# A change to a kernel

A Trainium2 kernel in raw Bass. Each change is traced through the code before it is run; then its result is given, and at the end why.

## The inputs

From the reference program:

~~~python
D_MODEL = 1024
BATCH = 1
SEQ = 2048
DEPTH = 1
DEC_BATCH = 8
DEC_SEQ = 8
PAST_LEN = 4096
PAGE_SIZE = 128
N_HEADS = 8
HEAD_DIM = 64
N_KV_HEADS = 2
ATTN_WIDTH = N_HEADS * HEAD_DIM
KV_WIDTH = N_KV_HEADS * HEAD_DIM
IDX_HEADS = 8
IDX_DIM = 64
IDX_ROPE_DIM = 32
TOPK_MAX = 256
CONV_CH = D_MODEL - ATTN_WIDTH
CONV_W = 31
D_FF = 2816
FFN_CONV_W = 3
PLE_DIM = 256
ROPE_THETA = 10000.0
EPS = 1e-6
Q_BLOCK = 128
NEG = -1e30
IN_Q = ATTN_WIDTH
IN_K = IN_Q + KV_WIDTH
IN_V = IN_K + KV_WIDTH
IN_QI = IN_V + IDX_HEADS * IDX_DIM
IN_KI = IN_QI + IDX_DIM
IN_WI = IN_KI + IDX_HEADS
D_IN = IN_WI + 2 * CONV_CH
kernel_name = 'hymba_dsa_conformer_convffn_step'
~~~

The reference program's inputs, by name, type and shape:

~~~text
x_prompt: float32 [1, 2048, 1024]
x_sample: float32 [8, 8, 1024]
p_prompt: float32 [1, 1, 2048, 256]
p_sample: float32 [1, 8, 8, 256]
cache_k: float32 [1, 320, 128, 2, 64]
cache_v: float32 [1, 320, 128, 2, 64]
cache_idx_k: float32 [1, 320, 128, 64]
state_conv: float32 [1, 8, 30, 512]
state_ffn_conv: float32 [1, 8, 2, 5632]
page_table: int32 [8, 32]
g_mix: float32 [1, 1024]
w_in: float32 [1, 1024, 2376]
g_idx_k: float32 [1, 64]
b_idx_k: float32 [1, 64]
w_dw: float32 [1, 31, 512]
b_dw: float32 [1, 512]
g_conv_ln: float32 [1, 512]
b_conv_ln: float32 [1, 512]
w_out: float32 [1, 1024, 1024]
g_ffn: float32 [1, 1024]
w_up: float32 [1, 1024, 5632]
w_ffn_conv: float32 [1, 3, 5632]
b_ffn_conv: float32 [1, 5632]
w_down: float32 [1, 2816, 1024]
g_ple: float32 [1, 1024]
w_ple_gate: float32 [1, 1024, 1024]
w_ple: float32 [1, 256, 1024]
g_final: float32 [1024]
~~~

## The kernel

This version passes the check below. Parts that the changes do not touch are left out, as marked.

~~~python
from contextlib import ExitStack
import numpy as np
import concourse.bass as bass
from concourse import mybir
F32 = mybir.dt.float32
BF16 = mybir.dt.bfloat16
I32 = mybir.dt.int32
ALU = mybir.AluOpType
ACT = mybir.ActivationFunctionType
AX_X = mybir.AxisListType.X
P = 128
D = 1024
KT_D = D // P
SEQ = 2048
DEC_B = 8
DEC_T = 8
NS = DEC_B * DEC_T
# ... lines 18 to 20 left out
HEADS = 8
# ... lines 22 to 27 left out
TILE = 512
N_TILES = SEQ // TILE
ALL = SEQ + NS
TOPK = 256
# ... lines 32 to 42 left out
ES = PAST + NS
class Counts:
    def __init__(self, eng):
        self.eng, self.n, self.loops = eng, {}, []
    def now(self, sem, off=0):
        v = self.n.get(sem.name, 0) + off
        for i, per in self.loops:
            if sem.name in per:
                v = i * per[sem.name] + v
        return v
    def next(self, sem, k=1):
        self.n[sem.name] = self.n.get(sem.name, 0) + k
        return self.now(sem)
class Turns:
    def __init__(self, counts, turns, per):
        self.c, self.turns, self.per = counts, turns, {s.name: k for s, k in per.items()}
    def __enter__(self):
        self.ctx = self.c.eng.Fori(0, self.turns)
        i = self.ctx.__enter__()
        self.start = dict(self.c.n)
        self.c.loops.append((i, self.per))
        return i
    def __exit__(self, kind, exc, tb):
        self.c.loops.pop()
        if kind is None:
            for s in set(self.c.n) | set(self.per):
                grown = self.c.n.get(s, 0) - self.start.get(s, 0)
                assert grown == self.per.get(s, 0), (s, grown, self.per.get(s, 0))
                self.c.n[s] = self.start.get(s, 0) + grown * self.turns
        return self.ctx.__exit__(kind, exc, tb)
def build(nc, a, out):
    ctx = ExitStack()
    with ctx:
        def sb(name, shape, dt=F32):
            return ctx.enter_context(nc.sbuf_tensor(name, shape, dt))
        def sem(name):
            return ctx.enter_context(nc.semaphore(name))
        H = sb("residual", [P, KT_D, TILE])
        RING = sb("weight_ring", [P, 2, 2048])
# ... lines 82 to 90 left out
        PLEIN = sb("ple_in", [P, 2, TILE])
        CAR = sb("ffn_carry", [P, 2 * FT, 2])
        CARS = sb("ffn_carry_sample", [P, 2 * FT, DEC_B * 2])
        WI = sb("idx_head_w", [P, SEQ // P, HEADS])
        WIS = sb("idx_head_w_sample", [P, HEADS // 2])
        MM = sb("const_mats", [P, 6, P])
        NDIAG = sb("neg_diag", [P, P], BF16)
        SELB = sb("neg_select", [NS, 4, P], BF16)
        CM = sb("causal", [P, 4, TILE], BF16)
        CMS = sb("causal_sample", [NS, NS], BF16)
        WV = sb("w_v_wi", [P, KT_D, P + HEADS])
        WPLE = sb("w_ple", [P, 2, D])
# ... lines 103 to 109 left out
        TINY = sb("tiny", [P, 4])
        NMAX = sb("neg_max", [P, HEADS])
        RSUM = sb("row_sum", [P, HEADS])
        RINV = sb("row_inv", [P, HEADS])
# ... lines 114 to 117 left out
        def view(at, shape, dt=F32):
            n = int(np.prod(shape))
# ... lines 120 to 122 left out
            if len(shape) == 2:
                v = v.rearrange("p (x y) -> p x y", x=shape[0])
            if len(shape) == 3:
                v = v.rearrange("p (x y z) -> p x y z", x=shape[0], y=shape[1])
# ... lines 127 to 129 left out
        KT = view(8192, [SEQ])
        KIT = view(10240, [SEQ])
        V = view(12288, [SEQ // P, P])
        Q = view(U0, [4, TILE])
        QI = view(U0 + 2048, [4, TILE])
        QS = view(U0 + 4096, [2, 4, P])
        SC = view(U0 + 5120, [SEQ])
        R = view(U0 + 7168, [2, TILE])
        NF = view(U0 + 8192, [SEQ], BF16)
        PR = view(U0 + 9216, [2, SEQ])
        PT = view(U0 + 13312, [2, TILE])
# ... lines 141 to 144 left out
        XCs = view(0, [KT_D, NS])
        XNs = view(512, [KT_D, NS])
        Qs = view(1024, [4, NS])
        QIs = view(1280, [4, NS])
        KTs = view(1536, [NS])
        KITs = view(1600, [NS])
        Vs = view(1664, [1, P])
        L0 = 1792
        KIS = view(L0, [4, PAST])
# ... lines 154 to 157 left out
        SCs = view(S0, [ES])
        SAs = SCs
        QZ = view(S0 + ES, [4, 4, P])
        NFs = view(S0 + ES, [ES], BF16)
        QF = view(S0 + ES + 2080, [4, P])
        QB = view(S0 + ES + 2592, [DEC_B, 64])
        Rs = view(S0 + ES + 3104, [2, TILE])
        PTs = view(S0 + ES + 4128, [2, TILE])
        AFs = view(U0, [FT, NS])
        UBs = view(U0 + FT * TILE, [2 * DEC_B * (DEC_T + 2)])
        TCs = view(U0 + FT * TILE + 1028, [2, NS])
        SLs = view(U0 + FT * TILE + 2052, [NS])
        PS = ctx.enter_context(nc.psum_tensor("ps", [P, 8, 512], F32))
        PP = [PS[:, b, :] for b in range(4)]
        AUX = PS[:, 4, :]
        NRM = PS[:, 5, :]
        TOK = PS[:, 6, :]
        S4 = PS[:, 4:8, :].rearrange("p b n -> p (b n)")
# ... lines 176 to 190 left out
        rope_done = sem("rope_done")
        sig_full = sem("glu_sigmoid_ready")
        glu_done = sem("glu_ready")
        conv_step = sem("conv_step")
        cc_full = sem("conv_centred")
        cn_full = sem("conv_scaled")
        cs_full = sem("conv_output_ready")
        tok_full = sem("token_major_ready")
        tok_used = sem("token_major_copied")
        pair_free = sem("pair_banks_free")
        up_in = sem("up_rows_ready")
        up_conv = sem("up_convolved")
        up_silu = sem("up_silu_ready")
        up_act = sem("up_product_ready")
        gate_sig = sem("gate_sigmoid_ready")
        ple_full = sem("ple_in_psum")
        gate_done = sem("gate_added")
        y_full = sem("y_ready")
        y_out = sem("y_stored")
# ... lines 210 to 216 stand in the diff
        nf_full = sem("selection_ready")
        m_full = sem("row_max_ready")
        s_exp = sem("exp_ready")
        sum_full = sem("row_inverse_ready")
        p_full = sem("probs_scaled")
        tr_full = sem("transposes_ready")
        pt_full = sem("probs_t_ready")
        pt_used = sem("probs_t_used")
        o_used = sem("attention_out_copied")
        pt_load = sem("page_table_loaded")
        ki_full = sem("idx_pages_loaded")
        k_full = sem("k_pages_loaded")
        v_full = sem("v_pages_loaded")
        zero_full = sem("spread_zeroed")
        qz_full = sem("sample_queries_spread")
        sc_full = sem("sample_scores_ready")
        hi_full = sem("upper_half_ready")
        dve_step = sem("dve_step")
        act_step = sem("act_step")
# ... lines 236 to 240 left out
        class Tile:
            def __init__(self, g):
                self.g = g
                self.sample = s = g == N_TILES
                self.n = NS if s else TILE
# ... lines 246 to 248 left out
                self.cols = slice(self.c0, self.c0 + self.n)
                self.m = NS if s else P
                self.blocks = self.n // self.m
                self.nch = g + 1
                self.e = self.nch * TILE
                self.xn = XNs if s else XN
                self.xc = XCs if s else XC
                self.q = Qs if s else Q
                self.qi = QIs if s else QI
                self.kt = KTs if s else KT[:, self.cols]
# ... lines 259 to 272 left out
        mat = {n: MM[:, k, :] for k, n in enumerate(("ones", "swap64", "swap32", "mean64", "mean512", "ident"))}
        @block.sync
        def _(sp):
# ... lines 276 to 278 left out
            def fetch(src, width, uses):
                s = item[0] % 2
                if n.loops or item[0] >= 2:
                    sp.wait_ge(mm_done, n.now(mm_done))
# ... lines 283 to 285 left out
            def stream(src, first, count, width, uses, before):
# ... lines 287 to 296 left out
                with Turns(n, count // 2, {mm_done: 2 * uses}) as i:
# ... lines 298 to 302 left out
            def pages(dst, src, i, first, done):
                page = sp.value_load(PTAB[0:1, bass.ds(i + first, 1)], min_val=0, max_val=src.shape[0] - 1)
                sp.dma_start(dst[:, bass.ds(i * PAGE, PAGE)], src[page, :, :]).then_inc(done, 16)
            for t in tiles:
# ... lines 307 to 314 left out
                if t.sample:
                    for bp in range(4):
                        if bp == 0:
                            sp.wait_ge(nf_full, BLOCKS + 1)
                        else:
                            sp.wait_ge(o_used, BLOCKS + bp)
                        with sp.Fori(0, 2 * N_PAGES) as i:
                            page = sp.value_load(PTAB[0:1, bass.ds(i + bp * 2 * N_PAGES, 1)], min_val=0,
                                                 max_val=a["k_t"].shape[0] - 1)
                            for dst, src, done in ((KB, a["k_t"], k_full), (VB, a["v_pages"], v_full)):
                                sp.dma_start(dst.rearrange("p s k -> p (s k)")[:, bass.ds(i * PAGE, PAGE)],
# ... lines 326 to 330 left out
        def _(pl):
            n = Counts(pl)
            for dst, name in ((MM, "mats"), (NDIAG, "ndiag"), (SELB, "selb"), (CM, "cm"), (CMS, "cms"),
# ... lines 334 to 337 left out
            pl.memset(TINY[:, :], 0.0)
# ... lines 339 to 341 left out
            for t in tiles:
# ... lines 343 to 350 left out
                pl.wait_ge(rope_done, 10 * g + 2)
# ... lines 352 to 354 left out
                pl.wait_ge(tok_used, 4 * g + t.blocks)
                if t.sample:
                    pl.dma_start(out["v"][cols, :], Vs[0:NS, 0, :]).then_inc(io_out, 16)
                else:
                    pl.dma_start(out["v"][cols, :].rearrange("(b p) n -> p b n", p=P),
                                 V[:, 4 * g:4 * g + 4, :]).then_inc(io_out, 16)
# ... lines 361 to 380 left out
                pl.sem_inc(tile_done, 1)
        @block.tensor
        def _(pe):
            n = Counts(pe)
            item, sqs, aux, toks, su = [0], [0], [0], [0], [0]
            mm = nc.tensor.matmul
            AUXB = [PS[:, 4, :], PS[:, 7, :]]
            def sum_squares(t, matrix, count):
                for k in range(count):
                    pe.wait_ge(sq_full, n.next(sq_full))
                    mm(NRM[:, 0:t.n], mat[matrix], SQ[:, sqs[0] % 2, 0:t.n], start=k == 0, stop=k == count - 1)\
# ... lines 392 to 398 left out
            def pair(t, banks, src):
                s = weights()
                w = RING[:, s, :].rearrange("p (m k n) -> p m k n", m=2, k=KT_D)
                for m in range(2):
                    for k in range(KT_D):
                        ins = mm(banks[m][:, 0:t.n], w[:, m, k, :], src[:, k, 0:t.n], start=k == 0,
                                 stop=k == KT_D - 1)
                    ins.then_inc(mm_done, 1)
            def to_aux(t, ready, matrix, src):
                pe.wait_ge(ready, n.next(ready))
                pe.wait_ge(aux_free, n.next(aux_free))
                mm(AUXB[aux[0] % 2][:, 0:t.n], mat[matrix], src, start=True, stop=True).then_inc(aux_full, 1)
                aux[0] += 1
            def in_proj(t):
                pe.wait_ge(xn_full, n.next(xn_full))
                banks = [PP[0:2], PP[2:4]]
# ... lines 415 to 431 left out
                            to_aux(t, raw_full, "swap32", RAW[:, m, 0:t.n])
                for b in range(t.blocks):
                    if toks[0]:
                        pe.wait_ge(tok_used, toks[0])
                    for k in range(KT_D):
                        ins = mm(TOK[0:t.m, 0:P + HEADS], t.xn[:, k, b * P:b * P + t.m], WV[:, k, :],
                                 start=k == 0, stop=k == KT_D - 1)
                    ins.then_inc(tok_full, 1)
                    toks[0] += 1
                pe.wait_ge(conv_step, 4 * CONV_W * (t.g + 1))
                pe.wait_ge(aux_free, n.next(aux_free))
                for j in range(4):
                    ins = mm(AUXB[aux[0] % 2][:, 0:t.n], mat["mean512"], t.xc[:, 4 + j, 0:t.n], start=j == 0,
                             stop=j == 3)
                ins.then_inc(aux_full, 1)
                aux[0] += 1
                sum_squares(t, "mean512", 4)
            def attention(t):
# ... lines 450 to 462 stand in the diff
                            u = h * nch + c
                            if u >= 4:
                                pe.wait_ge(s_read, n.now(s_read, u - 3))
# ... lines 466 to 512 stand in the diff
                pe.wait_ge(qz_full, 1)
                pe.wait_ge(ki_full, 16 * DEC_B * N_PAGES)
                base = n.now(s_read)
                def bank(u):
                    if u >= 4:
                        pe.wait_ge(s_read, base + u - 3)
                    return PS[:, 4 + u % 4, :]
                u = 0
                for hp in range(4):
                    for c in range(8):
                        S = bank(u)
                        for s in range(4):
                            ins = mm(S, QZ[:, hp, s, :], KIS[:, s, c * TILE:(c + 1) * TILE], start=s == 0,
                                     stop=s == 3)
                        ins.then_inc(s_full, 1)
                        u += 1
                    mm(bank(u)[:, 0:NS], QF[0:64, hp, :], KITs[0:64, :], start=True, stop=True).then_inc(s_full, 1)
                    u += 1
                pe.wait_ge(nf_full, BLOCKS + 1)
                for bp in range(4):
                    pe.wait_ge(k_full, 32 * N_PAGES * (bp + 1))
                    for c in range(9):
                        w = TILE if c < 8 else NS
                        S = bank(u)
                        u += 1
                        for b in range(2):
                            keys = KB[:, b, c * TILE:(c + 1) * TILE] if c < 8 else KTs[:, 0:NS]
                            mm(S[64 * b:64 * b + 64, 0:w], QB[:, 2 * bp + b, :], keys, start=True, stop=False,
                               skip_group_check=True)
                        mm(S[:, 0:w], SELB[:, bp, :], NFs[0:NS, c * TILE:c * TILE + w], start=False, stop=True,
                           skip_group_check=True).then_inc(s_full, 1)
                    pe.wait_ge(p_full, n.next(p_full))
                    pe.wait_ge(v_full, 32 * N_PAGES * (bp + 1))
                    if bp:
                        pe.wait_ge(o_used, BLOCKS + bp)
                    for c in range(9):
                        k4, w = (4, P) if c < 8 else (1, NS)
                        pe.wait_ge(pt_full, n.next(pt_full))
                        for k in range(k4):
                            at = c * TILE + k * P
                            ins = nc.tensor.transpose(PP[c % 2][0:w, k * P:(k + 1) * P], SAs[:, at:at + w],
                                                      mat["ident"])
                        ins.then_inc(tr_full, 1)
                        pe.wait_ge(pt_full, n.now(pt_full, 2))
                        for b in range(2):
                            for k in range(k4):
                                lhs = VB[:, b, (4 * c + k) * P:(4 * c + k + 1) * P] if c < 8 else Vs[0:NS, 0, :]
                                ins = mm(PP[2 + b][:, 0:64], lhs,
                                         PTs[0:w, c % 2, k * P + 64 * b:k * P + 64 * b + 64],
                                         start=c == 0 and k == 0, stop=c == 8)
                        ins.then_inc(pt_used, 1)
                pe.wait_ge(o_used, BLOCKS + 4)
            def pairs(t, src, count):
                pe.wait_ge(pair_free, n.now(pair_free, 2))
                base = item[0]
                with Turns(n, count // 2, {pair_free: 2, w_full[0]: 16, w_full[1]: 16}):
                    for p in range(2):
                        pe.wait_ge(pair_free, n.next(pair_free))
                        pair(t, PP[2 * p:2 * p + 2], src)
                item[0] = base + count
            def down(t):
                pe.wait_ge(pair_free, n.now(pair_free, 2))
                pe.wait_ge(up_act, 1 + UP_PAIRS * (t.g + 1))
                base = item[0]
                with Turns(n, KT_D // 2, {pair_free: 2, w_full[0]: 32, w_full[1]: 32}):
                    for m in range(2):
                        pe.wait_ge(pair_free, n.next(pair_free))
                        for half in range(2):
                            s = weights()
                            for k in range(HALF_FT):
                                ins = mm(PP[m][:, 0:t.n], RING[:, s, k * P:(k + 1) * P],
                                         t.af[:, half * HALF_FT + k, 0:t.n], start=half == 0 and k == 0,
                                         stop=half == 1 and k == HALF_FT - 1)
                            ins.then_inc(mm_done, 1)
                item[0] = base + DOWN_HALVES
            def gate(t):
                pe.wait_ge(pair_free, n.now(pair_free, 2))
                pe.wait_ge(xn_full, n.next(xn_full))
                for j in range(GATE_PAIRS):
                    if j:
                        pe.wait_ge(gate_done, 8 * t.g + 2 * j)
                    pair(t, PP[0:2], t.xn)
                    for m in range(2):
                        for k in range(2):
                            at = (2 * j + m) * P
                            ins = mm(PP[2 + m][:, 0:t.n], WPLE[:, k, at:at + P], PLEIN[:, k, 0:t.n], start=k == 0,
                                     stop=k == 1)
                    ins.then_inc(ple_full, 1)
            pe.wait_ge(c_full, 16 * 12)
            n.next(pt_full, 0)
# ... lines 603 to 619 left out
        def _(ac):
            n = Counts(ac)
            sqs, aux, toks = [0], [0], [0]
            A = nc.scalar
            AUXB = [PS[:, 4, :], PS[:, 7, :]]
            ac.sem_inc(pair_free, 2)
            ac.sem_inc(up_act, 1)
            ac.sem_inc(pt_full, 2)
            ac.sem_inc(sq_free, 2)
            def step(ins):
                ins.then_inc(act_step, 1)
                ac.wait_ge(act_step, n.next(act_step))
            def squares(t, src, count, ready=None):
                for k in range(count):
# ... lines 634 to 636 left out
                    A.activation(SQ[:, sqs[0] % 2, 0:t.n], src[:, k, 0:t.n], ACT.Square).then_inc(sq_full, 1)
                    sqs[0] += 1
            def std(t, src, scale):
                A.activation(RS[:, 0:t.n], src[:, 0:t.n], ACT.Sqrt, bias=EPSC[:, 0:1], scale=scale)\
                    .then_inc(rs_full, 1)
            def norm(t):
                squares(t, H, KT_D)
                ac.wait_ge(sq_free, n.now(sq_free, 2))
                std(t, NRM, 1.0 / D)
            def in_proj(t):
                g, w = t.g, t.n
                for m in range(2):
                    ac.wait_ge(mm_done, t.mm0 + 1 + m)
                    A.copy(RAW[:, m, 0:w], PP[m][:, 0:w]).then_inc(raw_full, 1)
                ac.wait_ge(cen_full, g + 1)
                A.activation(T3[:, 0:w], RAW[:, 1, 0:w], ACT.Square).then_inc(var_in, 1)
                ac.wait_ge(aux_full, 13 * g + 3)
                std(t, AUXB[(13 * g + 2) % 2], 1.0)
                for p in range(1, 5):
                    for m in range(2):
                        ac.wait_ge(mm_done, t.mm0 + 2 * p + m + 1)
                        ac.wait_ge(rope_done, 10 * g + 2 * p + m - 1)
                        A.mul(RAW[:, m, 0:w], PP[2 * (p % 2) + m][:, 0:w], 0.125 if p <= 2 else 1.0)\
                            .then_inc(raw_full, 1)
                for j in range(4):
                    ac.wait_ge(mm_done, t.mm0 + 10 + 2 * j + 2)
                    if j < 2:
                        ac.wait_ge(rope_done, 10 * g + 9 + j)
                    else:
                        ac.wait_ge(glu_done, 4 * g + j - 1)
                    A.activation(SG[:, j % 2, 0:w], PP[2 * ((j + 1) % 2) + 1][:, 0:w], ACT.Sigmoid)\
                        .then_inc(sig_full, 1)
                for b in range(t.blocks):
                    toks[0] += 1
                    ac.wait_ge(tok_full, toks[0])
                    at = 0 if t.sample else 4 * g + b
                    A.mul(WI[0:t.m, at, :], TOK[0:t.m, P:P + HEADS], WI_SCALE)
                    A.copy(Vs[0:NS, 0, :] if t.sample else V[:, at, :], TOK[0:t.m, 0:P]).then_inc(tok_used, 1)
                squares(t, t.xc[:, 4:8, :], 4, cc_full)
                ac.wait_ge(sq_free, n.now(sq_free, 2))
                std(t, NRM, 1.0)
                for j in range(4):
                    ac.wait_ge(cn_full, n.next(cn_full))
                    A.activation(t.xc[:, 4 + j, 0:w], t.xc[:, 4 + j, 0:w], ACT.Silu, bias=DWB[:, 2, j:j + 1],
                                 scale=DWB[:, 1, j:j + 1]).then_inc(cs_full, 1)
# ... lines 682 to 714 stand in the diff
                for s in range(4):
                    for half in range(2):
                        b = s + 4 * half
                        for h in range(2):
                            A.copy(QZ[64 * half:64 * half + 64, :, s, 64 * h + 8 * b:64 * h + 8 * b + 8],
                                   QIs[64 * h:64 * h + 64, :, 8 * b:8 * b + 8])
                for h in range(2):
                    A.copy(QF[0:64, :, 64 * h:64 * h + 64], QIs[64 * h:64 * h + 64, :, :])
                    A.copy(WIS[64 * h:64 * h + 64, :], WI[0:64, 0, h:HEADS:2])
                for kv in range(2):
                    for j in range(4):
                        at = 32 * kv + 8 * j
                        last = A.copy(QB[64 * kv:64 * kv + 64, :, at:at + 8],
                                      Qs[64 * kv:64 * kv + 64, j, :].rearrange("p (b t) -> p b t", b=DEC_B))
                last.then_inc(qz_full, 1)
                for u in range(36):
                    w = NS if u % 9 == 8 else TILE
                    ac.wait_ge(s_full, n.next(s_full))
                    ac.wait_ge(r_used, n.next(r_used))
                    A.activation(Rs[:, u % 2, 0:w], PS[:, 4 + u % 4, 0:w], ACT.Relu).then_inc(s_read, 1)
                ac.wait_ge(sc_full, 1)
                A.copy(HI[0:NS, :], SCs[NS:P, :]).then_inc(hi_full, 1)
                for bp in range(4):
                    for c in range(9):
                        w = TILE if c < 8 else NS
                        ac.wait_ge(s_full, n.next(s_full))
                        A.copy(SAs[:, c * TILE:c * TILE + w], PS[:, 4 + (36 + 9 * bp + c) % 4, 0:w])\
                            .then_inc(s_read, 1)
                    ac.wait_ge(m_full, n.next(m_full))
                    A.activation(SAs, SAs, ACT.Exp, bias=NMAX[:, 0:1], scale=1.0, accum_out=RSUM[:, 0:1])\
                        .then_inc(s_exp, 1)
                    for c in range(9):
                        w, k = (P, TILE) if c < 8 else (NS, P)
                        ac.wait_ge(tr_full, n.next(tr_full))
                        ac.wait_ge(pt_used, n.next(pt_used))
                        A.copy(PTs[0:w, c % 2, 0:k], PP[c % 2][0:w, 0:k]).then_inc(pt_full, 1)
                    ac.wait_ge(pt_used, n.now(pt_used, 2))
                    for b in range(2):
                        for kv in range(2):
                            r = slice(64 * kv, 64 * kv + 64)
                            at = 8 * (2 * bp + b)
                            last = A.copy(XCs[r, 0:4, at:at + 8],
                                          PP[2 + b][r, 32 * kv:32 * kv + 32].rearrange("p (j q) -> p j q", j=4))
# ... lines 758 to 763 stand in the diff
                        for m in range(2):
                            f = i * 4 + (2 * p + m)
                            ac.wait_ge(mm_done, f + (t.mm0 + MM_P + MM_O + 1))
                            src = t.seqs(PP[2 * p + m][:, 0:t.n])
                            state = car[:, bass.ds(f, 1), :].rearrange("p o (b t) -> p (o b) t", b=t.b)
                            A.copy(t.ub(m)[:, :, 0:2], state).then_inc(act_step, 1)
                            A.copy(t.ub(m)[:, :, 2:2 + t.t], src)
                            A.activation(t.tc[:, m, 0:t.n], PP[2 * p + m][:, 0:t.n], ACT.Identity,
                                         bias=FCW[:, bass.ds(f, 1), 3], scale=FCW[:, bass.ds(f, 1), 2])\
                                .then_inc(up_in, 1)
                            ac.wait_ge(act_step, n.next(act_step))
                            A.copy(TINY[:, 3:4], TINY[:, 2:3])
                            ins = A.copy(state, src[:, :, t.t - 2:t.t])
                            if m:
                                ins.then_inc(pair_free, 1)
                        ac.wait_ge(up_conv, n.next(up_conv))
                        A.activation(t.sl[:, 0:t.n], t.tc[:, 0, 0:t.n], ACT.Silu).then_inc(up_silu, 1)
            def gate(t):
                for k in range(KT_D):
# ... lines 783 to 785 left out
                    A.activation(SG[:, k % 2, 0:t.n], PP[k % 2][:, 0:t.n], ACT.Sigmoid).then_inc(gate_sig, 1)
# ... lines 787 to 808 left out
        def _(ve):
            n = Counts(ve)
            aux, ropes = [0], [0]
            W = nc.vector
            AUXB = [PS[:, 4, :], PS[:, 7, :]]
            ve.sem_inc(aux_free, 2)
            ve.sem_inc(r_used, 2)
            ve.sem_inc(pt_used, 2)
            def step(ins):
                ins.then_inc(dve_step, 1)
                ve.wait_ge(dve_step, n.next(dve_step))
            def rstd(t):
                ve.wait_ge(rs_full, n.next(rs_full))
                step(W.reciprocal(RS[:, 0:t.n], RS[:, 0:t.n]))
            def norm(t, which):
                rstd(t)
                for k in range(KT_D):
                    ins = W.scalar_tensor_tensor(out=t.xn[:, k, 0:t.n], in0=H[:, k, 0:t.n],
                                                 scalar=GAIN[:, which, k:k + 1], in1=RS[:, 0:t.n], op0=ALU.mult,
                                                 op1=ALU.mult)
                return ins
# ... lines 830 to 833 left out
            def rope(t, raw, table, dst):
                w = t.n
                if ropes[0]:
                    ve.wait_ge(rope_done, ropes[0])
                ropes[0] += 1
                W.tensor_tensor(T1[:, 0:w], raw, ROPE[:, table, 0:w], ALU.mult)
                S = next_aux()
                W.tensor_tensor(T2[:, 0:w], S[:, 0:w], ROPE[:, table + 1, 0:w], ALU.mult).then_inc(aux_free, 1)
                n.next(aux_free)
                ve.wait_ge(aux_free, n.now(aux_free, 2))
                W.tensor_tensor(dst, T1[:, 0:w], T2[:, 0:w], ALU.add).then_inc(rope_done, 1)
            def in_proj(t):
                g, w = t.g, t.n
                if t.sample or g:
                    if not t.sample:
                        W.tensor_copy(GLU.rearrange("p (j t) -> p j t", j=4)[:, :, 0:CONV_W - 1],
# ... lines 850 to 853 left out
                S = next_aux()
                W.tensor_tensor(RAW[:, 1, 0:w], RAW[:, 1, 0:w], S[:, 0:w], ALU.subtract).then_inc(cen_full, 1)
# ... lines 856 to 859 left out
                W.reciprocal(RS[:, 0:w], RS[:, 0:w]).then_inc(aux_free, 1)
                n.next(aux_free)
                ve.wait_ge(aux_free, n.now(aux_free, 2))
                W.tensor_tensor(RAW[:, 1, 0:w], RAW[:, 1, 0:w], RS[:, 0:w], ALU.mult).then_inc(aux_free, 1)
                n.next(aux_free)
                ve.wait_ge(aux_free, n.now(aux_free, 2))
                W.tensor_scalar(RAW[:, 1, 0:w], RAW[:, 1, 0:w], IDXLN[:, 0:1], IDXLN[:, 1:2], ALU.mult, ALU.add)\
# ... lines 867 to 874 left out
                for j in range(4):
                    ve.wait_ge(sig_full, n.next(sig_full))
                    ve.wait_ge(mm_done, t.mm0 + 10 + 2 * j + 1)
                    W.tensor_tensor(t.glu(j)[:, :, CONV_W - 1:], t.seqs(PP[2 * ((j + 1) % 2)][:, 0:w]),
                                    t.seqs(SG[:, j % 2, 0:w]), ALU.mult).then_inc(glu_done, 1)
                ve.wait_ge(glu_done, 4 * (g + 1))
                for j in range(4):
                    W.tensor_scalar(t.seqs(t.xc[:, 4 + j, 0:w]), t.glu(j)[:, :, 0:t.t], DWW[:, j, 0:1],
                                    DWB[:, 0, j:j + 1], ALU.mult, ALU.add).then_inc(conv_step, 1)
                n.next(conv_step, 4)
                with Turns(n, CONV_W - 1, {conv_step: 4}) as tap:
                    for j in range(4):
                        ve.wait_ge(conv_step, n.next(conv_step) + (-4))
                        W.scalar_tensor_tensor(out=t.seqs(t.xc[:, 4 + j, 0:w]), in0=t.glu(j)[:, :, bass.ds(tap + 1, t.t)],
                                               scalar=DWW[:, j, bass.ds(tap + 1, 1)],
                                               in1=t.seqs(t.xc[:, 4 + j, 0:w]), op0=ALU.mult, op1=ALU.add)\
                            .then_inc(conv_step, 1)
                ve.wait_ge(conv_step, n.now(conv_step))
                S = next_aux()
                for j in range(4):
                    W.tensor_tensor(t.xc[:, 4 + j, 0:w], t.xc[:, 4 + j, 0:w], S[:, 0:w], ALU.subtract)\
                        .then_inc(cc_full, 1)
                ve.wait_ge(rs_full, n.next(rs_full))
                W.reciprocal(RS[:, 0:w], RS[:, 0:w]).then_inc(aux_free, 1)
                n.next(aux_free)
                ve.wait_ge(aux_free, n.now(aux_free, 2))
                for j in range(4):
                    W.tensor_tensor(t.xc[:, 4 + j, 0:w], t.xc[:, 4 + j, 0:w], RS[:, 0:w], ALU.mult)\
                        .then_inc(cn_full, 1)
            def accumulate(first, S, relu, weight, lag):
                ve.wait_ge(s_read, n.next(s_read))
                n.next(r_used)
                if first:
                    W.tensor_scalar(S, relu, weight, None, ALU.mult).then_inc(r_used, 1)
# ... lines 909 to 928 stand in the diff
                                       op0=ALU.is_lt, op1=ALU.max).then_inc(nf_full, 1)
# ... lines 930 to 956 stand in the diff
                    c, hp = u % 9, u // 9
                    w = TILE if c < 8 else NS
                    accumulate(hp == 0, SCs[:, c * TILE:c * TILE + w], Rs[:, u % 2, 0:w], WIS[:, hp:hp + 1], 9)
                ve.wait_ge(r_used, n.now(r_used, 2))
# ... lines 961 to 967 stand in the diff
                    ve.wait_ge(s_exp, n.next(s_exp))
                    W.reciprocal(RINV[:, 0:1], RSUM[:, 0:1]).then_inc(sum_full, 1)
                    ve.wait_ge(sum_full, n.next(sum_full))
                    W.tensor_scalar(SAs, SAs, RINV[:, 0:1], None, ALU.mult).then_inc(p_full, 1)
            def add_to_residual(t, count, mm_off, uses, bank):
                with Turns(n, count // 2, {}) as i:
                    for p in range(2):
                        for m in range(2):
                            k = i * 4 + (2 * p + m)
                            ve.wait_ge(mm_done, k + (t.mm0 + mm_off + 1))
                            h = H[:, bass.ds(k, 1), 0:t.n].rearrange("p o n -> p (o n)")
                            ins = W.tensor_tensor(h, h, PP[2 * p + m][:, 0:t.n], ALU.add)
                        ins.then_inc(pair_free, 1)
            def add_down(t):
                with Turns(n, KT_D // 2, {}) as i:
                    for m in range(2):
                        k = i * 2 + m
                        ve.wait_ge(mm_done, i * 4 + (t.mm0 + MM_P + MM_O + MM_UP + 2 * m + 2))
                        h = H[:, bass.ds(k, 1), 0:t.n].rearrange("p o n -> p (o n)")
                        W.tensor_tensor(h, h, PP[m][:, 0:t.n], ALU.add).then_inc(pair_free, 1)
            def up(t):
                w = t.n
                with Turns(n, UP_PAIRS, {up_in: 2, dve_step: 2, up_silu: 1}) as f:
                    for m in range(2):
# ... lines 992 to 994 left out
                        step(W.scalar_tensor_tensor(out=tc, in0=t.ub(m)[:, :, 1:1 + t.t],
                                                    scalar=FCW[:, bass.ds(k, 1), 1], in1=tc, op0=ALU.mult,
                                                    op1=ALU.add))
                        ins = W.scalar_tensor_tensor(out=tc, in0=t.ub(m)[:, :, 0:t.t],
                                                     scalar=FCW[:, bass.ds(k, 1), 0], in1=tc, op0=ALU.mult,
                                                     op1=ALU.add)
                    ins.then_inc(up_conv, 1)
                    ve.wait_ge(up_silu, n.next(up_silu))
                    W.tensor_tensor(t.af[:, bass.ds(f, 1), 0:w].rearrange("p o n -> p (o n)"), t.sl[:, 0:w],
                                    t.tc[:, 1, 0:w], ALU.mult).then_inc(up_act, 1)
            def gate(t):
                w = t.n
                for k in range(KT_D):
# ... lines 1008 to 1013 left out
                    step(W.tensor_tensor(prod, SG[:, k % 2, 0:w], PP[2 + k % 2][:, 0:w], ALU.mult))
                    W.tensor_tensor(H[:, k, 0:w], H[:, k, 0:w], prod, ALU.add).then_inc(gate_done, 1)
# ... lines 1016 to 1034 left out
def constants():
    pos = np.concatenate([np.arange(SEQ), np.tile(PAST + np.arange(DEC_T), DEC_B)]).astype(np.float32)
    d = np.arange(P) % HD
    def table(width):
# ... lines 1039 to 1041 left out
        turned = (d < width)[:, None]
        sign = np.where(d < half, np.float32(-1), np.float32(1))[:, None]
        return (np.where(turned, np.cos(ang), np.float32(1)).astype(np.float32),
                np.where(turned, np.sin(ang) * sign, np.float32(0)).astype(np.float32))
# ... lines 1046 to 1057 left out
    selb = np.zeros((NS, 4, P), np.float32)
# ... lines 1059 to 1064 left out
    r, c = np.arange(NS)[:, None], np.arange(NS)[None, :]
    cms = np.where((r // DEC_T == c // DEC_T) & (c % DEC_T <= r % DEC_T), 0.0, NEG).astype(f32)
    return {"rope": rope, "mats": mats, "ndiag": ndiag, "selb": selb, "cm": cm, "cms": cms}
def layout(x):
    def feat(v):
        v = np.asarray(v)
        return np.moveaxis(v.reshape(v.shape[:-1] + (-1, P)), -1, 0)
    def tokens(pr, sa):
        v = np.concatenate([pr.reshape(SEQ, -1), sa.reshape(NS, -1)], 0)
        return v.T.reshape(-1, P, ALL).transpose(1, 0, 2)
    def pairs(w, cols):
        v = w[:, cols.reshape(-1)].reshape(w.shape[0] // P, P, -1, 2, P)
        return v.transpose(2, 1, 3, 0, 4).reshape(-1, P, 2 * w.shape[0])
# ... lines 1078 to 1085 left out
    heads = np.concatenate([np.concatenate([64 * j + ar, 64 * (j + 4) + ar]) for j in range(4)])
    out_rows = np.concatenate([heads, 512 + np.arange(512)])
# ... lines 1088 to 1092 left out
    def unpair(v):
        v = v.reshape(v.shape[:-1] + (2, FT, P))
        v = np.moveaxis(v, -1, 0)
        return np.swapaxes(v, -1, -2).reshape(v.shape[:-2] + (2 * FT,))
# ... lines 1097 to 1120 left out
def kernel(**inputs):
# ... lines 1122 to 1125 left out
    for name, v in layout({k: np.asarray(v) for k, v in inputs.items()}).items():
        v = np.ascontiguousarray(v)
        arrays[f"in_{name}"] = v
        a[name] = nc.dram_tensor(f"in_{name}", v.shape, mybir.dt.from_np(v.dtype), kind="ExternalInput").ap()
    for name, shape in OUTS.items():
# ... lines 1131 to 1147 left out
~~~

## The check

Each version is built for the chip and then run in the instruction-level simulator with its race detector on. The run must end, and the outputs must be finite and agree with the reference within bounds. A version can fail by a data race, a semaphore race, a deadlock, NaN or inf, wrong values, a read of memory that it has not written, or a refusal by the build. The simulator fills memory that was never written with NaN and refuses most reads of bytes that still belong to an earlier tile.

## Change 1, to the kernel above

~~~diff
--- before.py
+++ after.py
@@ -210,7 +210,9 @@
         io_out = sem("stores")
         car_in = sem("ffn_state_loaded")
         tile_done = sem("tile_done")
-        qs_full = sem("queries_staged")
+        qs_full = sem("idx_queries_staged")
+        qh_full = sem("head_queries_staged")
+        carrier = sem("wait_carrier")
         s_full = sem("scores_in_psum")
         s_read = sem("scores_read")
         r_used = sem("relu_used")
@@ -450,13 +452,8 @@
                 nch = t.nch
                 units = nch * HEADS
                 depth = {1: 4, 2: 2, 3: 1, 4: 1}[nch]
-                pe.wait_ge(cn_full, 4 * (t.g + 1))
-                pe.wait_ge(tok_used, 4 * (t.g + 1))
-                with Turns(n, 4, {qs_full: 1, s_read: units, nf_full: 1, s_exp: HEADS, p_full: HEADS,
-                                  pt_full: units, o_used: 1}):
+                def index():
                     pe.wait_ge(qs_full, n.next(qs_full))
-                    if t.g:
-                        pe.wait_ge(s_exp, n.now(s_exp))
                     for h in range(HEADS):
                         r = slice(64 * (h % 2), 64 * (h % 2) + 64)
                         for c in range(nch):
@@ -466,47 +463,59 @@
                             mm(PS[:, 4 + u % 4, :], QS[r, 1, h // 2, :], KIT[r, c * TILE:(c + 1) * TILE],
                                start=True, stop=True).then_inc(s_full, 1)
                     n.next(s_read, units)
-                    pe.wait_ge(nf_full, n.next(nf_full))
-                    def scores(h):
-                        j, kv = h // 2, h % 2
-                        r = slice(64 * kv, 64 * kv + 64)
-                        if h >= depth:
-                            pe.wait_ge(s_exp, n.now(s_exp, h - depth + 1))
-                        for c in range(nch):
-                            S = PS[:, 4 + (h * nch % 4 if nch < 3 else 0) + c, :]
-                            mm(S, QS[r, 0, j, :], KT[r, c * TILE:(c + 1) * TILE], start=True, stop=False)
-                            ins = mm(S, NDIAG[:, :], NF[:, c * TILE:(c + 1) * TILE], start=False, stop=True)
-                        ins.then_inc(s_full, 1)
-                    def values(h):
-                        j, kv = h // 2, h % 2
-                        pe.wait_ge(p_full, n.next(p_full))
-                        O = PP[2][64 * kv:64 * kv + 64, j * P:(j + 1) * P]
-                        def turn(c):
-                            pe.wait_ge(pt_full, n.now(pt_full, h * nch + c + 1))
-                            for k in range(4):
-                                kc = 4 * c + k
-                                ins = nc.tensor.transpose(PP[(h * nch + c) % 2][:, k * P:(k + 1) * P],
-                                                          PR[:, h % 2, kc * P:(kc + 1) * P], mat["ident"])
-                            ins.then_inc(tr_full, 1)
-                        turn(0)
-                        for c in range(nch):
-                            if c + 1 < nch:
-                                turn(c + 1)
-                            u = h * nch + c
-                            pe.wait_ge(pt_full, n.now(pt_full, u + 3))
-                            for k in range(4):
-                                ins = mm(O, V[:, 4 * c + k, 64 * kv:64 * kv + 64], PT[:, u % 2, k * P:(k + 1) * P],
-                                         start=c == 0 and k == 0, stop=c == nch - 1 and k == 3)
-                            ins.then_inc(pt_used, 1)
+                def scores(h):
+                    j, kv = h // 2, h % 2
+                    r = slice(64 * kv, 64 * kv + 64)
+                    if h == 0:
+                        pe.wait_ge(nf_full, n.next(nf_full))
+                        pe.wait_ge(qh_full, n.next(qh_full))
+                        pe.wait_ge(s_read, n.now(s_read))
+                    if h >= depth:
+                        pe.wait_ge(s_exp, n.now(s_exp, h - depth + 1))
+                    for c in range(nch):
+                        S = PS[:, 4 + (h * nch % 4 if nch < 3 else 0) + c, :]
+                        mm(S, QS[r, 0, j, :], KT[r, c * TILE:(c + 1) * TILE], start=True, stop=False)
+                        ins = mm(S, NDIAG[:, :], NF[:, c * TILE:(c + 1) * TILE], start=False, stop=True)
+                    ins.then_inc(s_full, 1)
+                def values(h):
+                    j, kv = h // 2, h % 2
+                    pe.wait_ge(p_full, n.next(p_full))
+                    O = PP[2][64 * kv:64 * kv + 64, j * P:(j + 1) * P]
+                    def turn(c):
+                        pe.wait_ge(pt_full, n.now(pt_full, h * nch + c + 1))
+                        for k in range(4):
+                            kc = 4 * c + k
+                            ins = nc.tensor.transpose(PP[(h * nch + c) % 2][:, k * P:(k + 1) * P],
+                                                      PR[:, h % 2, kc * P:(kc + 1) * P], mat["ident"])
+                        ins.then_inc(tr_full, 1)
+                    turn(0)
+                    for c in range(nch):
+                        if c + 1 < nch:
+                            turn(c + 1)
+                        u = h * nch + c
+                        pe.wait_ge(pt_full, n.now(pt_full, u + 3))
+                        for k in range(4):
+                            ins = mm(O, V[:, 4 * c + k, 64 * kv:64 * kv + 64], PT[:, u % 2, k * P:(k + 1) * P],
+                                     start=c == 0 and k == 0, stop=c == nch - 1 and k == 3)
+                        ins.then_inc(pt_used, 1)
+                def heads():
+                    scores(0)
                     for h in range(HEADS):
-                        scores(h)
-                        if h:
-                            values(h - 1)
-                    values(HEADS - 1)
+                        if h + 1 < HEADS:
+                            scores(h + 1)
+                        values(h)
                     n.next(s_exp, HEADS)
                     n.next(pt_full, units)
-                    n.next(o_used)
-                    pe.wait_ge(o_used, n.now(o_used))
+                    pe.wait_ge(o_used, n.next(o_used))
+                pe.wait_ge(cn_full, 4 * (t.g + 1))
+                pe.wait_ge(tok_used, 4 * (t.g + 1))
+                index()
+                with Turns(n, 3, {qs_full: 1, qh_full: 1, s_read: units, nf_full: 1, s_exp: HEADS, p_full: HEADS,
+                                  pt_full: units, o_used: 1}):
+                    pe.wait_ge(s_read, n.now(s_read))
+                    index()
+                    heads()
+                heads()
             def sample_attention(t):
                 pe.wait_ge(cn_full, 4 * (t.g + 1))
                 pe.wait_ge(tok_used, 4 * t.g + 1)
@@ -682,33 +691,35 @@
             def attention(t):
                 nch = t.nch
                 units = nch * HEADS
-                ac.wait_ge(rope_done, 10 * (t.g + 1))
-                with Turns(n, 4, {s_full: units + HEADS, r_used: units, m_full: HEADS, tr_full: units,
-                                  pt_used: units}) as i:
-                    A.copy(QS[:, 1, :, :], QI[:, :, bass.ds(i * P, P)])
-                    A.copy(QS[:, 0, :, :], Q[:, :, bass.ds(i * P, P)]).then_inc(qs_full, 1)
+                def index(i):
+                    A.copy(QS[:, 1, :, :], QI[:, :, bass.ds(i * P, P)]).then_inc(qs_full, 1)
                     for u in range(units):
                         ac.wait_ge(s_full, n.next(s_full))
                         ac.wait_ge(r_used, n.next(r_used) + (1 if nch == 1 else 0))
                         A.activation(R[:, u % 2, :], PS[:, 4 + u % 4, :], ACT.Relu).then_inc(s_read, 1)
-                    def turned(h):
-                        for c in range(nch):
-                            u = h * nch + c
-                            ac.wait_ge(tr_full, n.next(tr_full))
-                            ac.wait_ge(pt_used, n.next(pt_used))
-                            A.copy(PT[:, u % 2, :], PP[u % 2][:, :]).then_inc(pt_full, 1)
+                def heads(i):
+                    A.copy(QS[:, 0, :, :], Q[:, :, bass.ds(i * P, P)]).then_inc(qh_full, 1)
                     for h in range(HEADS):
                         n.next(s_full)
                         ac.wait_ge(m_full, n.next(m_full))
                         S = PS[:, 4 + (h * nch % 4 if nch < 3 else 0):8, :].rearrange("p b n -> p (b n)")[:, 0:t.e]
                         A.activation(PR[:, h % 2, 0:t.e], S, ACT.Exp, bias=NMAX[:, h:h + 1], scale=1.0,
                                      accum_out=RSUM[:, h:h + 1]).then_inc(s_exp, 1)
-                        if h:
-                            turned(h - 1)
-                    turned(HEADS - 1)
+                        for c in range(nch):
+                            u = h * nch + c
+                            ac.wait_ge(tr_full, n.next(tr_full))
+                            ac.wait_ge(pt_used, n.next(pt_used))
+                            A.copy(PT[:, u % 2, :], PP[u % 2][:, :]).then_inc(pt_full, 1)
                     ac.wait_ge(pt_used, n.now(pt_used, 2))
                     A.copy(XC[:, 0:4, bass.ds(i * P, P)], PP[2].rearrange("p (j q) -> p j q", j=4))\
                         .then_inc(o_used, 1)
+                ac.wait_ge(rope_done, 10 * (t.g + 1))
+                index(0)
+                with Turns(n, 3, {s_full: units + HEADS, r_used: units, m_full: HEADS, tr_full: units,
+                                  pt_used: units}) as i:
+                    index(i + 1)
+                    heads(i)
+                heads(3)
             def sample_attention(t):
                 ac.wait_ge(zero_full, 1)
                 ac.wait_ge(rope_done, 10 * (t.g + 1))
@@ -758,6 +769,7 @@
                     last.then_inc(o_used, 1)
             def up(t):
                 car = CARS if t.sample else CAR
+                A.preload_act_table(ACT.Silu)
                 with Turns(n, UP_PAIRS // 2, {up_act: 2, up_conv: 2, act_step: 4}) as i:
                     for p in range(2):
                         ac.wait_ge(up_act, n.next(up_act))
@@ -909,20 +921,24 @@
                 else:
                     W.scalar_tensor_tensor(out=S, in0=relu, scalar=weight, in1=S, op0=ALU.mult, op1=ALU.add)\
                         .then_inc(r_used, 1)
-            def select(S, mask, last, nf):
+            ROUNDS = TOPK // 8
+            def mask_scores(S, mask, last):
+                ve.wait_ge(r_used, n.now(r_used, 2))
                 e = S.shape[-1]
-                ve.wait_ge(r_used, n.now(r_used, 2))
                 W.tensor_tensor(S[:, e - last:e], S[:, e - last:e], mask, ALU.add).then_inc(dve_step, 1)
                 n.next(dve_step)
+            def take_eights(S, rounds):
                 m8 = M8[0:S.shape[0], :]
-                with Turns(n, TOPK // 8, {dve_step: 2}):
+                with Turns(n, rounds, {dve_step: 2}):
                     ve.wait_ge(dve_step, n.now(dve_step))
-                    W.tensor_copy(TINY[:, 1:2], TINY[:, 0:1])
+                    ve.sem_inc(carrier, 1)
                     W.max(m8, S).then_inc(dve_step, 1)
                     ve.wait_ge(dve_step, n.next(dve_step))
-                    W.tensor_copy(TINY[:, 1:2], TINY[:, 0:1])
+                    ve.sem_inc(carrier, 1)
                     W.match_replace(S, m8, S, TAKEN).then_inc(dve_step, 1)
                     n.next(dve_step)
+            def not_selected(S, mask, last, nf):
+                e = S.shape[-1]
                 ve.wait_ge(dve_step, n.now(dve_step))
                 step(W.tensor_scalar(nf, S, TAKEN * 0.9, None, ALU.is_gt))
                 W.scalar_tensor_tensor(out=nf[:, e - last:e], in0=mask, scalar=-1.0, in1=nf[:, e - last:e],
@@ -930,27 +946,41 @@
             def attention(t):
                 nch = t.nch
                 units = nch * HEADS
-                with Turns(n, 4, {s_read: units, r_used: units, dve_step: 2 * (TOPK // 8) + 2,
-                                  s_full: units + HEADS, s_exp: HEADS, sum_full: HEADS}) as i:
+                S = SC[:, 0:t.e]
+                def mask(i):
+                    return CM[:, bass.ds(i, 1), :].rearrange("p o n -> p (o n)")
+                def index(i):
                     for u in range(units):
                         c = u % nch
                         wcol = WI[:, bass.ds(i + 4 * t.g, 1), u // nch]
                         accumulate(u < nch, SC[:, c * TILE:(c + 1) * TILE], R[:, u % 2, :], wcol, nch)
-                    select(SC[:, 0:t.e], CM[:, bass.ds(i, 1), :].rearrange("p o n -> p (o n)"), TILE, NF[:, 0:t.e])
-                    n.next(s_full, units)
-                    def inverse(h):
+                    mask_scores(S, mask(i), TILE)
+                def heads(rounds):
+                    for h in range(HEADS):
+                        ve.wait_ge(s_full, n.next(s_full))
+                        SP = PS[:, 4 + (h * nch % 4 if nch < 3 else 0):8, :].rearrange("p b n -> p (b n)")
+                        W.tensor_reduce(NMAX[:, h:h + 1], SP[:, 0:t.e], AX_X, ALU.max, negate=True)\
+                            .then_inc(m_full, 1)
+                        if rounds:
+                            take_eights(S, rounds[0])
                         ve.wait_ge(s_exp, n.next(s_exp))
                         W.reciprocal(RINV[:, h:h + 1], RSUM[:, h:h + 1]).then_inc(sum_full, 1)
                         ve.wait_ge(sum_full, n.next(sum_full))
                         W.tensor_scalar(PR[:, h % 2, 0:t.e], PR[:, h % 2, 0:t.e], RINV[:, h:h + 1], None, ALU.mult)\
                             .then_inc(p_full, 1)
-                    for h in range(HEADS):
-                        ve.wait_ge(s_full, n.next(s_full))
-                        S = PS[:, 4 + (h * nch % 4 if nch < 3 else 0):8, :].rearrange("p b n -> p (b n)")[:, 0:t.e]
-                        W.tensor_reduce(NMAX[:, h:h + 1], S, AX_X, ALU.max, negate=True).then_inc(m_full, 1)
-                        if h:
-                            inverse(h - 1)
-                    inverse(HEADS - 1)
+                        if rounds:
+                            take_eights(S, rounds[1])
+                index(0)
+                take_eights(S, ROUNDS)
+                not_selected(S, mask(0), TILE, NF[:, 0:t.e])
+                n.next(s_full, units)
+                with Turns(n, 3, {s_read: units, r_used: units, dve_step: 2 * ROUNDS + 2,
+                                  s_full: units + HEADS, s_exp: HEADS, sum_full: HEADS}) as i:
+                    n.next(s_full, units)
+                    index(i + 1)
+                    heads((1, ROUNDS // HEADS - 1))
+                    not_selected(S, mask(i + 1), TILE, NF[:, 0:t.e])
+                heads(None)
             def sample_attention(t):
                 ve.wait_ge(qz_full, 1)
                 for u in range(36):
@@ -961,7 +991,9 @@
                 ve.engine_nop().then_inc(sc_full, 1)
                 ve.wait_ge(hi_full, 1)
                 step(W.tensor_tensor(SCs[0:NS, :], SCs[0:NS, :], HI[0:NS, :], ALU.add))
-                select(SCs[0:NS, :], CMS[:, :], NS, NFs[0:NS, :])
+                mask_scores(SCs[0:NS, :], CMS[:, :], NS)
+                take_eights(SCs[0:NS, :], ROUNDS)
+                not_selected(SCs[0:NS, :], CMS[:, :], NS, NFs[0:NS, :])
                 for bp in range(4):
                     ve.wait_ge(s_read, n.next(s_read, 9))
                     W.tensor_reduce(NMAX[:, 0:1], SAs, AX_X, ALU.max, negate=True).then_inc(m_full, 1)
~~~

### Trace

1. The diff, hunk by hunk.
- Semaphores: `qs_full` is renamed on the device; `qh_full` and `carrier` are new.
- PE `attention`: split into `index()` (QS[:,1], KIT, banks 4-7) and `heads()` (QS[:,0], KT, NF, PR, PT, PP[0..2]). The order is index(0), three turns of index(i+1) and heads(i), then heads(3). The `s_exp` wait under `if t.g` goes.
- ACT `attention`: the same split. The two QS copies are parted, one into each half with its own increment, and the PT copies of head h directly follow exp(h).
- ACT `up`: `A.preload_act_table(ACT.Silu)`.
- DVE: `select` becomes `mask_scores`, `take_eights`, `not_selected`, and the TINY copies become `ve.sem_inc(carrier, 1)`.
- DVE `attention`: index(i+1) precedes heads(i), with the rounds spread between heads.
- DVE sample: the three pieces are called in sequence.

2. Turn counts. PE per turn: qs_full 1, s_read units, nf_full 1, qh_full 1, s_exp 8, p_full 8, pt_full units, o_used 1; each has a matching `n.next`. ACT: index gives s_full and r_used units; heads gives s_full 8, m_full 8, tr_full and pt_used units. DVE: `mask_scores` 1, rounds 8 x (1 + 32//8 - 1) = 32 at 2 each, `step` 1, so dve_step is 66 = 2 * 32 + 2. s_full is units + 8. Nested `take_eights` multiplies its growth by its turns on exit, so `now` in the outer loop stays true. The assertions hold.

3. s_full across engines. PE issues, for nch=1 (units 8): index(0) to 8, index(1) to 16, heads(0) to 24, index(2) to 32, heads(1) to 40, index(3) to 48, heads(2) to 56, heads(3) to 64. ACT waits 1..8, 9..16, then counts 8 per heads. DVE counts 8 before the loop, then 8 more at the turn's start, so head 0 of block 0 waits 17, which is PE's scores(0). Last turn: head 0 waits 49; final heads 57..64. All agree.

4. Can index(i+1) overwrite banks 4-7 still being read? In turn 0 `pe.wait_ge(s_read, n.now(s_read))` awaits every relu read of index(0). In turn 1 PE has passed `pe.wait_ge(o_used, n.next(o_used))`, which ACT raises after all eight exps; each exp follows `m_full`, hence the DVE reduce. The dropped `s_exp` wait is covered by the previous tile's o_used. Going the other way, scores(0) waits `s_read` after the index count, so the relus of index(i+1) have left those banks.

5. Score banks inside heads. nch=1: head h uses bank 4 + h%4, and depth 4 makes scores(4) await s_exp of head 0. nch=2: banks 4-5 and 6-7, with depth 2. nch=3 and 4: depth 1, so scores(1) awaits exp(0). No other engine is then in the bank being written; the Trainium skill's PSUM page makes a same-bank, same-quadrant overlap of two engines an error, and none is found.

6. Does the new head order lock up? PE: scores(0), scores(1), values(0), scores(2), and so on. With depth 1, scores(h+1) needs exp(h). ACT: exp(h), then the PT copies of h, which need tr_full, hence values(h), hence p_full(h). DVE: reduce(h), one round, s_exp(h), scale, p_full(h), three rounds, reduce(h+1). For h=0: scores(0), reduce, exp(0), p_full and scores(1), transposes, copies, then exp(1). For h=7 no scores follow and values(7) runs. No cycle. Across blocks, ACT's index(1) relus from u=2 on await r_used, which DVE raises after the selection of block 0; DVE needs only index(0) for that. It advances.

7. PT and PP[0..1]. pt_full starts at 2; turn u waits u+1, meaning copies 0..u-2 are done. The value matmul waits u+3, meaning copy u is done. ACT waits pt_used u+1, so PT[u%2] was used by unit u-2. This holds at u=0 and at the last unit, and exp(h+2) writes PR[h%2] only after the tr_full of head h.

8. QS halves. ACT rewrites QS[:,1] for i+1 after awaiting every s_full of index(i), so PE has finished reading it. QS[:,0] is rewritten after the previous heads' last exp, which follows m_full and s_full of head 7. PE's first read of QS[:,0] waits `qh_full` 1, 2, 3, 4, and of QS[:,1] `qs_full`. Both names have their writer.

9. NF. Could `not_selected` for i+1 overwrite NF while heads(i) reads it? DVE has awaited s_full of head 7 by then, and that increment sits on the last NDIAG matmul of the head; matmuls complete in order by the Trainium skill's tensor-engine page. PE takes nf_full 1 before heads(0) and 4 before heads(3). The sample count BLOCKS + 1 is unchanged.

10. SC while heads run. index(i+1) starts by overwriting SC, last read by `tensor_scalar(nf, S, ...)` inside `step`, which waits for completion. For nch=1, accumulate u reads SC written by u-1: ACT's relu u waits r_used with the extra 1, so s_read orders it. For nch>=2 the two-unit lag covers u-nch. `mask_scores` awaits all r_used, and the first round awaits its dve_step.

11. The carrier. Does the wait still hold `W.max` and `W.match_replace`? `ve.wait_ge(dve_step, ...)` stands on the DVE's stream before `ve.sem_inc(carrier, 1)`, and the maximum comes later in that stream. The same `sem_inc` call is already made on DVE with `aux_free`. The Trainium skill's vector page says that a DRAIN does not make a read after write safe; here the semaphore wait remains, and only the dummy copy goes. Nobody waits on `carrier`, so no wait can be met wrongly.

12. Small reuses. NMAX[:,h] for the next block is written after s_exp of this one. RSUM[:,h] is rewritten after m_full of the next block, past the reciprocal. RINV[:,h] is rewritten after a later s_exp, which follows p_full through PE and ACT. `bass.ds(3 * P, P)` and mask(i+1) with i up to 2 stay inside four blocks.

13. The table preload. It names no tensor; the loop behind it uses Copy, Identity and Silu. The scalar page says the back end places a load before every activation that needs one, so an added load costs time only. The builder's acceptance of the call is not shown.

14. Weighing. No fault is met. The riskiest new access is index(i+1) writing banks 4-7 ahead of heads(i), closed by `pe.wait_ge(s_read, n.now(s_read))` on both sides and by the o_used wait. What is left is the builder's treatment of the preload and the carrier; the forecast is a pass.

Verdict before the run: it passes the check (chance of passing: 83 in 100).

### Result

The version passed the check.

## Why change 1 passed

A near version deadlocked:

~~~text
DeadlockException: Deadlock detected!
simulate(): machine quiescent with 7 timeline(s) still parked — deadlock:
  Core 0: DVE waits for ACT, ACT waits for DVE.
  The program has branches, so an instruction said to be still to come may never run.
  Core 0: DVE is stuck at I-16410 (FusedRegOps, just before kernel.py:919): scores_read (Sem142) is 8 and must be >= 9. ACT I-7609 (Activation, kernel.py:698) would add 1, but comes 38 instructions after I-7531, where ACT is stuck; 223 more instructions would add to it.
[cut]
~~~

From that version to this one:

~~~diff
--- before.py
+++ after.py
@@ -513,6 +513,7 @@
                 with Turns(n, 3, {qs_full: 1, qh_full: 1, s_read: units, nf_full: 1, s_exp: HEADS, p_full: HEADS,
                                   pt_full: units, o_used: 1}):
+                    pe.wait_ge(s_read, n.now(s_read))
+                    index()
                     heads()
-                    index()
                 heads()
             def sample_attention(t):
@@ -717,6 +718,6 @@
                 with Turns(n, 3, {s_full: units + HEADS, r_used: units, m_full: HEADS, tr_full: units,
                                   pt_used: units}) as i:
+                    index(i + 1)
                     heads(i)
-                    index(i + 1)
                 heads(3)
             def sample_attention(t):
@@ -973,4 +974,5 @@
                 take_eights(S, ROUNDS)
                 not_selected(S, mask(0), TILE, NF[:, 0:t.e])
+                n.next(s_full, units)
                 with Turns(n, 3, {s_read: units, r_used: units, dve_step: 2 * ROUNDS + 2,
                                   s_full: units + HEADS, s_exp: HEADS, sum_full: HEADS}) as i:
@@ -979,5 +981,4 @@
                     heads((1, ROUNDS // HEADS - 1))
                     not_selected(S, mask(i + 1), TILE, NF[:, 0:t.e])
-                n.next(s_full, units)
                 heads(None)
             def sample_attention(t):
~~~

The riskiest spot is the order of the two halves across engines. In each turn DVE runs `index(i + 1)`, then `heads((1, ROUNDS // HEADS - 1))`. PE and ACT must use that order, since each half passes semaphores between all three. Here they do: PE issues `index()` then `heads()`, ACT `index(i + 1)` then `heads(i)`.

The near version shows what this prevents. PE and ACT ran the head half first; DVE ran the index half first. With 8 units in the first tile, `scores_read (Sem142) is 8 and must be >= 9`: DVE wants the first relu of index(1). ACT I-7609, in `index`, would add it, but ACT is stuck earlier at I-7531, likely on `m_full`, whose increment sits in DVE's `heads`, behind DVE's own stuck wait. The message names DVE and ACT waiting on each other; the wait at I-7531 itself is cut.

Putting the index half first exposes banks 4-7. `pe.wait_ge(s_read, n.now(s_read))` before `index()` covers the relus of index(0), the same wait at `h == 0` in `scores` covers the later relus, and `pe.wait_ge(o_used, n.next(o_used))` covers the previous heads. The rule comes from the code: engines that feed each other per half need an order of halves without a cycle.

On a chip. No chip run of this version is shown, and a pass in the simulator leaves that open.

The trace in hindsight. The forecast was right. Step 6 decided it, with step 4 closing the bank reuse that the order brings. One false detail, in step 6: "relus from u=2 on await r_used". In the first tile (nch=1) the extra 1 makes u=1 wait: r_used stands at 2 + 8 = 10 after index(0), u=0 of index(1) needs 10 and u=1 needs 11. From u=2 holds only for nch of 2 or more; the conclusion stands. Step 6 tested the order without saying that the other order on PE and ACT would lock. The pass settles, for the build and simulator, the doubts of step 14 about the preload and the carrier.

To carry over. When a loop is split into halves that are software-pipelined over several engines, write out each engine's order of halves and check that no engine waits for a half that its partner reaches only after needing this engine.
